# A change to a kernel

A Trainium2 kernel in raw Bass. Each change is traced through the code before it is run; then its result is given, and at the end why.

## The inputs

From the reference program:

~~~python
D_MODEL = 1024
BATCH = 1
SEQ = 256
DEPTH = 1
PLE_DIM = 256
MLA_HEADS = 8
MLA_NOPE_DIM = 64
MLA_ROPE_DIM = 32
MLA_V_DIM = 64
Q_LORA_RANK = 384
KV_LORA_RANK = 256
SB_HEADS = 8
SB_HEAD_DIM = 64
MLA_WIDTH = MLA_HEADS * MLA_V_DIM
SB_WIDTH = SB_HEADS * SB_HEAD_DIM
MIX_WIDTH = MLA_WIDTH + SB_WIDTH
IN_SPLITS = (Q_LORA_RANK,
             Q_LORA_RANK + KV_LORA_RANK,
             Q_LORA_RANK + KV_LORA_RANK + MLA_ROPE_DIM,
             Q_LORA_RANK + KV_LORA_RANK + MLA_ROPE_DIM + SB_WIDTH,
             Q_LORA_RANK + KV_LORA_RANK + MLA_ROPE_DIM + 2 * SB_WIDTH)
IN_COLS = Q_LORA_RANK + KV_LORA_RANK + MLA_ROPE_DIM + 3 * SB_WIDTH
ROPE_THETA = 10000.0
Q_BLOCK = 128
N_EXPERTS = 32
TOP_K = 4
D_FF = 1024
SWIGLU_LIMIT = 7.0
SWIGLU_ALPHA = 1.702
EXPERT_BLOCK = 128
RMS_EPS = 1e-6
MAX_POS_OFFSET = 4096
N_ATTN_HEADS = 8
HEAD_DIM = 64
D_ATTN = N_ATTN_HEADS * HEAD_DIM
MOBA_BLOCK = 256
MOBA_TOPK = 3
Q_CHUNK = 16
N_BUCKETS = 32
MAX_DISTANCE = 128
def setup_inputs(seed=0):
    out = dict(first_inputs(seed))
    for name, value in second_inputs(seed + 1).items():
        if name != "x":
            out[name + "_2"] = value
    return out
def setup_inputs(seed=0):
    import zlib
    import numpy as np
    out = dict(_drawn_inputs(seed))
    spreads = {}
    factors = {'b_gu': 8.0,
     'b_dn': 8.0,
     'g_ple': 6.768,
     'b_r_2': 23.438,
     'b_i_2': 8.0,
     'b_conv_ffn_2': 3.468}
    for name, (base, spread) in spreads.items():
        noise = np.random.default_rng([zlib.crc32(name.encode()), seed]).standard_normal(out[name].shape)
        drawn = base * np.exp(spread * noise) if base else spread * noise
        out[name] = __import__('jax').numpy.asarray(drawn.astype(out[name].dtype))
    for name, factor in factors.items():
        out[name] = (out[name] * factor).astype(out[name].dtype)
    return out
~~~

## The kernel

This version passes the check below. Parts that the changes do not touch are left out, as marked.

~~~python
import math
from contextlib import ExitStack
import numpy as np
import concourse.bass as bass
from concourse import mybir
F32 = mybir.dt.float32
F32R = mybir.dt.float32r
I32 = mybir.dt.int32
U32 = mybir.dt.uint32
ALU = mybir.AluOpType
ACT = mybir.ActivationFunctionType
AX = mybir.AxisListType
P = 128
T = 256
D = 1024
KD = D // P
NE = 32
CAP = 64
# ... lines 19 to 21 left out
EPS = 1e-6
# ... lines 23 to 27 left out
class Queue:
    def __init__(self, sem):
        self.sem, self.items, self.n = sem, [], 0
    def __call__(self, fn, *waits, sig=True):
        self.items.append((flat(waits), fn, sig))
        self.n += sig
        return (self.sem, self.n) if sig else None
    def last(self):
        return (self.sem, self.n)
    def emit(self, eng):
        seen = {}
        for waits, fn, sig in self.items:
# ... lines 40 to 46 left out
    def raw(self, fn, *waits):
        self.items.append((flat(waits), fn, False))
class Round:
    def __init__(self, sem):
        self.sem, self.items, self.n = sem, [], 0
    def __call__(self, fn, *waits, sig=1):
        self.items.append((flat(waits), fn, sig))
        self.n += sig
        return (self, self.n)
    def emit(self, eng, i):
        seen = {}
        for waits, fn, sig in self.items:
# ... lines 59 to 65 left out
def flat(waits):
    out = []
    for w in waits:
        if w is None:
            continue
        if isinstance(w, list):
            out += flat(w)
        else:
            out.append(w)
    return out
# ... lines 76 to 88 left out
def build_program(nc, I, out, stop=None):
    ctx = ExitStack()
    with ctx:
# ... lines 92 to 100 left out
        arena = sb("arena", [P, 18432])
        W = sb("W", [P, 2, 2, SLOTW], F32R)
        X = sb("X", [P, 2, KD, T], F32R)
        xin = (X[:, 0], X[:, 1])
        ident = sb("ident", [P, P])
        cols = sb("cols", [P, 264])
        msk = sb("msk", [P, 3, T])
        sm = sb("sm", [P, 320])
        wr = sb("wr", [P, KD, NE])
        posi = sb("posi", [P, 2], I32)
        ps = ctx.enter_context(nc.psum_tensor("ps", [P, 8, 512], F32))
        skew = nc.dram_tensor("skew", [8, P, 512], F32, kind="Internal").ap()
        PE = Queue(sem("s_pe"))
        A = Queue(sem("s_act"))
        V = Queue(sem("s_dve"))
        G = Queue(sem("s_pool"))
        SP = Queue(sem("s_sp"))
# ... lines 118 to 126 left out
        def dma(q, name, dst, src, *waits):
            s = sem(name)
            q(lambda e: e.dma_start(dst, src).then_inc(s, 16), *waits, sig=False)
            return (s, 16)
# ... lines 131 to 136 left out
        def load(src, cols_n, **shape):
# ... lines 138 to 140 left out
            dst = places[i][:, 0:cols_n]
            if shape:
                dst = dst.rearrange("p (a b) -> p a b", **shape)
# ... lines 144 to 150 left out
        def landed(n):
            return (slot_sem[loads[n][2]], 16 * loads[n][4])
        def mm(o, l, r, start, stop, *waits, sig=False):
            return PE(lambda e: e.matmul(o, l, r, start=start, stop=stop), *waits, sig=sig)
        def tr(o, i, *waits, sig=False):
            n = i.shape[0]
            return PE(lambda e: e.transpose(o, i, ident[0:n, 0:n]), t_ident, *waits, sig=sig)
        def act(o, i, f, *waits, **kw):
            return A(lambda e: e.activation(o, i, f, **kw), *waits)
        def vcopy(o, i, *waits):
            return V(lambda e: e.tensor_copy(o, i), *waits)
        def vts(o, i, s1, s2, op0, op1, *waits):
            if op1 is None:
                return V(lambda e: e.tensor_scalar(o, i, s1, None, op0), *waits)
            return V(lambda e: e.tensor_scalar(o, i, s1, s2, op0, op1), *waits)
        def vtt(o, a, b, op, *waits):
            return V(lambda e: e.tensor_tensor(o, a, b, op), *waits)
        def vstt(o, a, s, b, op0, op1, *waits):
            return V(lambda e: e.scalar_tensor_tensor(out=o, in0=a, scalar=s, in1=b, op0=op0, op1=op1), *waits)
        def vred(o, i, op, *waits):
            return V(lambda e: e.tensor_reduce(o, i, AX.X, op), *waits)
        def vrecip(o, i, *waits):
            return V(lambda e: e.reciprocal(o, i), *waits)
        bank_free = [None] * 8
# ... lines 175 to 198 left out
        rows = {}
        small = [[], [], [], []]
        used = [0, 0, 0, 0]
        def rowload(tile, name, src, n, q=G):
# ... lines 203 to 215 left out
        col0 = (0, 88, 176, 77)
        def col(name, k=0):
            tile, r = rows[name]
            c = col0[tile] + r + k
            return cols[:, c:c + 1]
# ... lines 221 to 227 left out
        brt = sm[:, 16:48]
        t_brt = dma(G, "d_brt", brt, bc(I["b_router"], [P, 32]))
# ... lines 230 to 252 left out
        L_gu, L_dn = {}, {}
# ... lines 254 to 264 left out
        take_turns([i for i in turn["order"][first:] + turn["order"][:first] if i < NSLOT])
# ... lines 266 to 273 left out
        L2_up = [cload(wup, half * 2816 + i * 256) for i in range(11) for half in range(2)]
        L2_dn = [kload(I["w_down_2"][0], 2 * j, 2, 0, 1024) for j in range(11)]
        ss = sm[:, 112:116]
        rs = sm[:, 116:120]
        rn = [0]
        def rstd(parts, *waits, c0=0):
            ts = []
            for c, (src, junk, n) in enumerate(parts, c0):
                ts.append(act(junk, src, ACT.Square, *waits, accum_out=ss[:, c:c + 1]))
            tv = []
            for c, (src, junk, n) in enumerate(parts, c0):
                tv.append(vts(rs[:, c:c + 1], ss[:, c:c + 1], 1.0 / n, EPS, ALU.mult, ALU.add, ts[c - c0]))
# ... lines 286 to 298 stand in the diff
        busy = [None, None]
        def splitter(order, first=1):
            todo, parts = list(order), {}
            def more():
                i = len(parts)
# ... lines 304 to 310 left out
                a = act(hi, w, ACT.Copy, landed(n), busy[b])
                freed[n] = vtt(lo, w, hi.bitcast(F32), ALU.subtract, a)
                parts[n] = (hi, lo, freed[n], b)
            def done(n, tok):
                busy[parts[n][3]] = tok
                more()
            for _ in range(first):
                more()
            return parts, done, more
        def mm3(o, x, w, start, stop, waits, wide, sig=False):
            pairs = ((x[0], w[0]), (x[0], w[1]), (x[1], w[0])) if wide else ((w[0], x[0]), (w[0], x[1]), (w[1], x[0]))
            for i, (l, r) in enumerate(pairs):
                tok = mm(o, l, r, start and i == 0, stop and i == 2, waits if i == 0 else [], sig=sig and i == 2)
            return tok
        def to_parts(src, hi, lo, k0, nk, gain, waits, free):
            toks = []
            for k in range(0, nk, 2):
                b = nb()
                m = min(2, nk - k)
                for j in range(m):
                    for t in range(2):
                        last = tr(ps[:, b, j * T + t * P:j * T + (t + 1) * P],
                                  src[:, t, (k0 + k + j) * P:(k0 + k + j + 1) * P],
                                  waits, bank_free[b], sig=(j == m - 1 and t == 1))
                for j in range(m):
                    a = act(hi[:, k + j, :], ps[:, b, j * T:(j + 1) * T], ACT.Copy, last, t_cols, free, scale=gain(k + j))
                for j in range(m):
                    tk = vstt(lo[:, k + j, :], ps[:, b, j * T:(j + 1) * T], gain(k + j), hi[:, k + j, :].bitcast(F32),
                              ALU.mult, ALU.subtract, a)
                bank_free[b] = tk
                toks.append(tk)
            return toks
        def rows_parts(x, ks, where, ncols, waits, parts, done, before=(), width=512):
            nn = -(-ncols // width)
            bs = [[nb() for _ in range(nn)] for _ in range(2)]
# ... lines 346 to 361 left out
        def columns_parts(x, s, m, bank_ap, waits, parts):
            hi, lo, ready, _ = parts[s]
            c = slice(m * P, (m + 1) * P)
            for k in range(KD):
                tok = mm3(bank_ap, [y[:, k, :] for y in x], (hi[:, k, c], lo[:, k, c]), k == 0, k == KD - 1,
                          [waits, ready], False, sig=(k == KD - 1))
            return tok
        def to_columns(src, dst, k0, nk, gain, waits, free):
            toks = []
            for k in range(0, nk, 2):
                b = nb()
                m = min(2, nk - k)
                for j in range(m):
                    for t in range(2):
                        last = tr(ps[:, b, j * T + t * P:j * T + (t + 1) * P],
                                  src[:, t, (k0 + k + j) * P:(k0 + k + j + 1) * P],
                                  waits, bank_free[b], sig=(j == m - 1 and t == 1))
                if (k // 2) % 2 == 0:
                    for j in range(m):
                        tk = vts(dst[:, k + j, :], ps[:, b, j * T:(j + 1) * T], gain(k + j), None, ALU.mult, None,
                                 last, t_cols, free)
                else:
                    for j in range(m):
                        tk = act(dst[:, k + j, :], ps[:, b, j * T:(j + 1) * T], ACT.Copy, last, t_cols, free,
                                 scale=gain(k + j))
                bank_free[b] = tk
                toks.append(tk)
            return toks
        def rows_product(xT, nk, slots, per, ncols, waits):
            width = min(512, ncols)
            nn = -(-ncols // width)
            bs = [[nb() for _ in range(nn)] for _ in range(2)]
            last = None
            for k in range(nk):
                s = slots[k // per]
                w = slot(s, (per, ncols))
                for t in range(2):
                    for n in range(nn):
# ... lines 400 to 403 left out
                        tok = mm(ps[:, b, 0:c1 - n * width], xT[:, k, t * P:(t + 1) * P], w[:, k % per, n * width:c1],
                                 k == 0, end, waits, landed(s), bank_free[b] if k == 0 else None, sig=end or free)
# ... lines 406 to 409 left out
        def columns_product(xT, slots, per, ncols, m, bank_ap, waits, sig):
            for k in range(KD):
                w = slot(slots[k // per], (per, ncols))
                tok = mm(bank_ap, w[:, k % per, m * P:(m + 1) * P], xT[:, k, :], k == 0, k == KD - 1,
                         waits, landed(slots[k // per]), sig=(k == KD - 1))
# ... lines 415 to 423 left out
        SM = ar(9216, 3072)
# ... lines 425 to 435 left out
        t_u = norm_rows(h, u, u, [(0, D)], t_x)
        parts, done, ahead = splitter(L_a + L_qk + L_v + L_uq + [L_ukv])
        t_cols = stage_columns(3)
        t_uT = to_parts(u, *xin, 0, KD, lambda k: col("g_attn", k), t_u, None)
        ahead()
        bs = [[nb(), nb()] for _ in range(2)]
# ... lines 442 to 474 left out
        for i, s in enumerate(L_qk):
            dst = (qsT, ksT)[i // 2][:, 2 * (i % 2):2 * (i % 2) + 2, :]
# ... lines 477 to 486 left out
        def rope(x1, x2, o1, o2, c, s, tmp1, tmp2, *waits):
            a = vtt(tmp1, x2, s, ALU.mult, *waits)
            b_ = vtt(tmp2, x1, s, ALU.mult, *waits)
# ... lines 490 to 516 left out
        for tile in (0, 1, 2):
            t_cols = [t_cols, stage_columns(tile)]
        b0, b1, last = pair_scores(qsT, ksT, t_qsk)
# ... lines 520 to 550 left out
        bs, last = rows_parts(xin, range(KD), lambda k: (L_v[k // 4], k % 4), 512, lambda k: t_uT, parts,
# ... lines 552 to 560 left out
        bank_free[rb] = act(R8, ps[0:8, rb, :], ACT.Copy, t_rb)
        t_skew = dma(G, "d_skew", skew, bc(R8.unsqueeze(1), [8, P, 512]), bank_free[rb])
        t_w = [act(zl[0][1], zl[0][1], ACT.Exp, t_sum[0])]
        bs, last = rows_parts(xin, (0, 1, 2), lambda k: (L_uq[k // 2], k % 2), 768, lambda k: t_cT[k // 2], parts, done,
# ... lines 565 to 572 left out
        bs, last = rows_parts(xin, (3, 4), lambda k: (L_ukv, k - 3), 1024, lambda k: t_cT[k // 2], parts, done)
# ... lines 574 to 583 left out
        for t in range(2):
            t_k.append(vcopy(kh[:, t, :, 64:96], bc(prow[:, t, 640:672].unsqueeze(1), [P, 8, 32]), t_kr, t_in))
            for c in range(2):
                b = bs[t][c]
                src = ps[:, b, :].rearrange("p (h d) -> p h d", h=4)
# ... lines 589 to 591 left out
        def heads_to_columns(src, dst, waits):
            toks = []
            for hd in range(0, 8, 2):
                b = nb()
                for j in range(2):
                    for t in range(2):
                        last = tr(ps[0:96, b, j * T + t * P:j * T + (t + 1) * P],
                                  src[:, t, (hd + j) * 96:(hd + j + 1) * 96], waits, bank_free[b],
# ... lines 600 to 607 left out
        for hd in range(8):
# ... lines 609 to 613 left out
        for hd in range(8):
# ... lines 615 to 621 left out
        for j in range(2):
            bank_free[bm0[j]] = vstt(S0[:, 4 * j:4 * j + 4, :], ps[:, bm0[j], :].rearrange("p (a b) -> p a b", a=4), MLS,
                                     bc(msk[:, 0, P:T].unsqueeze(1), [P, 4, P]), ALU.mult, ALU.add, last0, t_msk, sm_free)
            t_s0.append(bank_free[bm0[j]])
        for j in range(4):
            bank_free[bm1[j]] = vstt(S1[:, 2 * j:2 * j + 2, :], ps[:, bm1[j], :].rearrange("p (a b) -> p a b", a=2), MLS,
                                     bc(msk[:, 0, :].unsqueeze(1), [P, 2, T]), ALU.mult, ALU.add, t_m1[2 * j + 1], t_msk, sm_free)
            t_s1.append(bank_free[bm1[j]])
        mx = sm[:, 120:136]
        rsum = sm[:, 136:152]
        def softmax(buf, w0, w1):
            x = []
            for t, (st, w) in enumerate(zip(halves(buf), (w0, w1))):
                m = vred(mx[:, 8 * t:8 * t + 8], st, ALU.max, w)
                m = vts(mx[:, 8 * t:8 * t + 8], mx[:, 8 * t:8 * t + 8], -1.0, None, ALU.mult, None, m)
                for hd in range(8):
                    c = 8 * t + hd
                    x.append(act(st[:, hd, :], st[:, hd, :], ACT.Exp, m, bias=mx[:, c:c + 1], accum_out=rsum[:, c:c + 1]))
            return x, x[-1]
        def weigh_columns(buf, order, PT, waits, ptfree, engines):
            s0, s1 = halves(buf)
            blocks = [(hd, s0[:, order(hd), :]) for hd in range(8)]
            for hd in range(8):
                blocks += [(8 + hd, s1[:, order(hd), 0:P]), (8 + hd, s1[:, order(hd), P:T])]
            toks = [None] * 24
            for g in range(0, 24, 4):
                b = nb()
                for j in range(4):
                    last = tr(ps[:, b, j * P:(j + 1) * P], blocks[g + j][1], waits(blocks[g + j][0]), bank_free[b], sig=(j == 3))
                o = PT[:, g * P:(g + 4) * P]
                if engines[(g // 4) % len(engines)] is A:
                    bank_free[b] = act(o, ps[:, b, :], ACT.Copy, last, ptfree)
                else:
                    bank_free[b] = vcopy(o, ps[:, b, :], last, ptfree)
                for j in range(4):
                    toks[g + j] = bank_free[b]
            return toks, last
        def weigh_values(PT, v, toks, vwaits):
# ... lines 660 to 662 left out
            for hd in range(8):
                t0 = mm(ps[:, bo[0], hd * 64:hd * 64 + 64], pt[:, hd, :], vv[:, 0, hd, :], True, True,
                        toks[hd], bank_free[bo[0]], vwaits, sig=(hd == 7))
            for hd in range(8):
                o = ps[:, bo[1], hd * 64:hd * 64 + 64]
                mm(o, pt[:, 8 + 2 * hd, :], vv[:, 0, hd, :], True, False, toks[8 + 2 * hd], bank_free[bo[1]])
                t1 = mm(o, pt[:, 9 + 2 * hd, :], vv[:, 1, hd, :], False, True, sig=(hd == 7))
# ... lines 670 to 674 left out
        t_e, t_r = softmax(SM, t_s0, t_s1)
# ... lines 676 to 679 left out
        t_r = vrecip(rsum, rsum, t_r)
        junk = ar(8192, 2, 512)
# ... lines 682 to 686 left out
        parts, done, ahead = splitter([L_o[j] for j in (2, 3, 0, 1)])
        bo, t_mv = weigh_values(PT, vm, tk, t_vm)
        t_ms = to_parts(sbh, X[:, 0, 4:8], X[:, 1, 4:8], 0, 4, lambda k: col("g_out_sb", k), t_sn, None)
        ahead()
        t_m = []
        for t in range(2):
            o = mlh[:, t].rearrange("p (h d) -> p h d", h=8)
            i = ps[:, bo[t], :].rearrange("p (h d) -> p h d", h=8)
            bank_free[bo[t]] = vtt(o, i, bc(rsum[:, 8 * t:8 * t + 8].unsqueeze(2), [P, 8, 64]), ALU.mult, t_mv[t], t_r)
            t_m.append(bank_free[bo[t]])
        t_mn = norm_rows(mlh, mlh, junk, [(0, 512)], t_m)
        t_mm = []
        def latent_half():
            t_mm.extend(to_parts(mlh, *xin, 0, 4, lambda k: col("g_out_mla", k), t_mn, None))
        bs, last = rows_parts(xin, (4, 5, 6, 7, 0, 1, 2, 3), lambda k: (L_o[k // 2], k % 2), 1024,
                              lambda k: t_ms[k // 2 - 2] if k >= 4 else t_mm[k // 2], parts, done, {0: latent_half})
        t_h = []
        for t in range(2):
            for n in range(2):
                b = bs[t][n]
                hs = h[:, t, n * 512:(n + 1) * 512]
                bank_free[b] = vtt(hs, hs, ps[:, b, :], ALU.add, last)
# ... lines 709 to 715 stand in the diff
            for n, (dst, src, i, before, _) in enumerate(loads):
                if n == L_pp and stop != "attn":
                    q.raw(lambda e: most.__setitem__(q, e.value_load(over, min_val=0, max_val=T - 1)), t_over)
                    rounds(q, OD)
                if before is not None and before not in freed:
                    break
                w = [freed[before]] if before is not None else [arena_free if i >= NSLOT else None]
# ... lines 723 to 729 stand in the diff
                SP.emit(e)
            @block.gpsimd
            def _(e):
                G.emit(e)
            @block.scalar
# ... lines 735 to 740 left out
            def _(e):
                PE.emit(e)
        if stop == "attn":
            return run(finish([t_h, t_wr, t_brt]))
        posm = sm[:, 160:224].rearrange("p (t e) -> p t e", t=2)
        gate = sm[:, 224:288].rearrange("p (t e) -> p t e", t=2)
        t_sb = [PE.last(), V.last(), A.last()]
        Sr = X[:, :, :, :].rearrange("p a k t -> p (a k t)").rearrange("p (t e s) -> p t e s", t=2, e=NE)
        GTr = W[:, :, :, :].rearrange("p a b n -> p (a b n)").rearrange("p (e t) -> p e t", e=NE)
        S, GT = Sr.bitcast(F32), GTr.bitcast(F32)
        bgu = ar(0, 2048)
        xg = [ar(2048 + 2048 * i, KD, 4 * CAP) for i in range(2)]
        glu, lin, sig, actv = (ar(6144 + 512 * i, 512) for i in range(4))
        uTp = ar(8192, KD, T)
        actT = [ar(8192 + 512 * i, 4, P) for i in range(2)]
        yb = [ar(9216 + 512 * i, 512) for i in range(2)]
        lg = ar(10240, 2, NE)
# ... lines 758 to 768 left out
        bdn = ar(11136, D)
        Sg = msk[:, 0:2, :].rearrange("p t (e c s) -> p t e c s", e=2, c=2)
        t0 = G(lambda e: e.memset(tri, 1.0), t_sb)
        t_tri = G(lambda e: e.affine_select(out=tri, in_=tri, compare_op=ALU.is_ge, fill=0.0, base=0,
                                            pattern=[[1, P]], channel_multiplier=-1), t0)
        t_i32 = G(lambda e: e.iota(i32, [[1, NE]], base=0, channel_multiplier=0, allow_small_or_imprecise_dtypes=True))
# ... lines 775 to 783 stand in the diff
                last = mm(ps[:, bl[t], 0:NE], uTp[:, k, t * P:(t + 1) * P], wr[:, k, :], k == 0, k == KD - 1,
# ... lines 785 to 791 stand in the diff
        x = act(e8, e8, ACT.Exp, a)
        a = vcopy(f8, i8, t_m8)
        o = vtt(oh, bc(i32.unsqueeze(1).unsqueeze(1), [P, 2, 4, NE]), bc(f8[:, :, 0:4].unsqueeze(3), [P, 2, 4, NE]),
                ALU.is_equal, a, t_i32, t_sb)
        a = vred(z8, e8, ALU.add, x)
        a = vrecip(z8, z8, a)
        a = vtt(e8, e8, bc(z8.unsqueeze(2), [P, 2, 4]), ALU.mult, a)
        a = vtt(oh, oh, bc(e8.unsqueeze(3), [P, 2, 4, NE]), ALU.mult, a, o)
        t_g = vred(gate, oh.rearrange("p t j e -> p t e j"), ALU.add, a)
        t_mk = vts(mk, gate, 0.0, None, ALU.is_gt, None, t_g)
# ... lines 802 to 804 left out
        last = mm(ps[:, b, NE:2 * NE], tri, mk[:, 1, :], False, True, sig=True)
        t = vtt(posm, ps[:, b, 0:2 * NE].rearrange("p (t e) -> p t e", t=2), mk, ALU.mult, last)
        bank_free[b] = t
        t_pm = vts(posm, posm, -1.0, None, ALU.add, None, t)
        t_S = []
        for j in range(8):
            c = slice(4 * j, 4 * j + 4)
            t_S.append(vtt(Sr[:, :, c, :], bc(iota.unsqueeze(1).unsqueeze(1), [P, 2, 4, CAP]),
                           bc(posm[:, :, c].unsqueeze(3), [P, 2, 4, CAP]), ALU.is_equal, t_pm, t_iota, t_sb))
        Y = [[0, 1], [2, 3]]
        GB, LB, DB, TB = 4, 5, 6, 7
        t_xg = {}
        gu_tok = {}
        def gather(j, i, bank):
            dst = xg[j % 2]
            for a in range(2):
                k = 2 * i + a
                for t in range(2):
                    last = mm(ps[:, bank, a * 256:(a + 1) * 256], u[:, t, k * P:(k + 1) * P], S[:, t, 4 * j:4 * j + 4, :],
                              t == 0, t == 1, t_S[j], bank_free[bank], sig=(t == 1 and a == 1))
            for a in range(2):
                k = 2 * i + a
                bank_free[bank] = act(dst[:, k, :], ps[:, bank, a * 256:(a + 1) * 256], ACT.Copy, last,
                                      [gu_tok[4 * j - 5]] if j >= 2 else None, scale=col("g_moe", k))
            t_xg.setdefault(j, []).append(bank_free[bank])
# ... lines 830 to 849 left out
        def place_columns(i):
            c = slice(2 * i, 2 * i + 2)
            ts = [vcopy(Sg[:, t], bc(S[:, t, c, :].unsqueeze(2), [P, 2, 2, CAP]), t_S[i // 2], state.get("sg"), t_sb)
                  for t in range(2)]
            for j in range(2):
                for t in range(2):
                    a = tr(ps[:, TB, j * T + t * P:j * T + (t + 1) * P], Sg[:, t, j].rearrange("p c s -> p (c s)"), ts,
# ... lines 857 to 863 left out
            bank_free[DB] = vcopy(gs[:, c], ps[:, DB, 0:2], g)
            t_gs.append(bank_free[DB])
            bank_free[TB] = act(GTr[:, c, :], ps[:, TB, :].rearrange("p (a b) -> p a b", a=2), ACT.Copy, a, t_sb)
            t_GT.append(bank_free[TB])
        t_act, t_aT, t_yb, t_dn, t_sc2 = {}, {}, {}, {}, {}
        def experts_up(e):
            x = xg[(e // 4) % 2]
            c0 = (e % 4) * CAP
# ... lines 872 to 883 stand in the diff
            for half, bank in ((0, GB), (1, LB)):
                for c in range(2):
                    mm(ps[c * 64:c * 64 + 64, bank, :], bc(ident[:, e:e + 1], [P, CAP]),
                       bgu[:, half * D + c * 512:half * D + (c + 1) * 512], True, False, t_bgu, bank_free[bank])
        def experts_act(e):
            tok = gu_tok[e]
            tg = vts(glu, ps[:, GB, :], 7.0, None, ALU.min, None, tok)
            bank_free[GB] = tg
            t_sg = act(sig, glu, ACT.Sigmoid, tg, scale=1.702)
            tl = vts(lin, ps[:, LB, :], 7.0, -7.0, ALU.min, ALU.max, tok)
            bank_free[LB] = tl
            ta = vstt(lin, lin, 1.0, glu, ALU.add, ALU.mult, tl, tg)
            t_act[e] = vtt(actv, lin, sig, ALU.mult, ta, t_sg, t_aT.get(e - 1))
        def experts_turn(e):
            for j in range(4):
                last = tr(ps[:, TB, j * P:(j + 1) * P], actv[:, j * P:(j + 1) * P], t_act[e], bank_free[TB], sig=(j == 3))
            t_aT[e] = bank_free[TB] = act(actT[e % 2], ps[:, TB, :].rearrange("p (j m) -> p j m", j=4), ACT.Copy, last,
                                          t_dn.get(e - 2))
        def experts_down(e):
            for kk in range(KD):
                w = slot(L_dn[e][kk // 2], (2, D))
                a = actT[e % 2][:, kk % 4, (kk // 4) * 64:(kk // 4) * 64 + 64]
                for c in range(2):
                    tok = mm(ps[c * 64:c * 64 + 64, DB, :], a, w[:, kk % 2, c * 512:(c + 1) * 512], kk == 0, kk == KD - 1,
                             t_aT[e], landed(L_dn[e][kk // 2]), bank_free[DB], sig=(c == 1 and kk % 2 == 1))
                if kk % 2:
                    freed[L_dn[e][kk // 2]] = tok
            t_dn[e] = tok
            t_yb[e] = bank_free[DB] = act(yb[e % 2], ps[:, DB, :], ACT.Copy, tok, t_sc2.get(e - 2), t_gs[e // 2],
                                          scale=gs[:, e:e + 1])
        def experts_scatter(e):
            for t in range(2):
                for c in range(2):
                    tok = mm(ps[:, Y[t][c], :], GT[c * 64:c * 64 + 64, e, t * P:(t + 1) * P], yb[e % 2][c * 64:c * 64 + 64, :],
# ... lines 918 to 927 stand in the diff
            experts_act(e)
            if e % 2 == 0:
                place_columns(e // 2)
            if e // 4 + 1 < NE // 4:
                gather(e // 4 + 1, e % 4, TB)
# ... lines 933 to 939 left out
        t_h = []
        for t in range(2):
            for c in range(2):
                hs = h[:, t, c * 512:(c + 1) * 512]
                bank_free[Y[t][c]] = vtt(hs, hs, ps[:, Y[t][c], :], ALU.add, t_sc2[NE - 1])
                t_h.append(bank_free[Y[t][c]])
# ... lines 946 to 987 left out
        ox = [OA(lambda e, i, k=k: e.activation(xo[:, k, :], ps[:, GB, k * CAP:(k + 1) * CAP], ACT.Copy,
                                                scale=col("g_moe", k)), a) for k in range(KD)]
# ... lines 990 to 992 left out
        for half, bank in ((0, GB), (1, LB)):
# ... lines 994 to 1037 left out
        t_h = [V(lambda e: e.memset(sm[:, 298:299], 0.0))]
        t_pend = PE(lambda e: e.transpose(ps[0:1, TB, 0:P], m1, ident[:, :]), bank_free[TB])
        t_aend = A(lambda e: e.activation(sm[:, 299:300], m1, ACT.Copy))
        t_end = [t_h, t_pend, t_aend]
        bank_free[TB] = t_pend
# ... lines 1043 to 1046 left out
        gfin = ar(5120, 1024)
        Bb, PT3 = ar(0, 3072), ar(0, 3072)
        wbd = [ar(3072 + 512 * i, 4, P) for i in range(2)]
        S2 = ar(4096, 3072)
        q2, k2 = ar(7168, 4, T), ar(8192, 4, T)
        rg, ig = ar(7168, 4, T), ar(8192, 4, T)
        gmix, gffn = ar(9216, 1024), ar(10240, 1024)
        v2 = ar(11264, 2, 512)
        xr, gr, xc = (ar(12288 + 1024 * i, 4, T) for i in range(3))
        junk = ar(15360, 2, D)
        pp = ar(12288, 2, D)
        def gain_row(name, g, src, *waits):
            return dma(G, name, g, bc(src, [P, D]), *waits)
        t_moe = [gu_tok[NE - 1]]
        t_p = dma(G, "d_p", prow2, I["p"][0, 0].rearrange("(t p) d -> p t d", p=P), t_moe)
        t_gfin = gain_row("d_gfin", gfin, I["g_final"].rearrange("(a d) -> a d", a=1), t_moe)
# ... lines 1063 to 1065 left out
        t_wz = G(lambda e: e.memset(ar(3072, 1024), 0.0), t_end)
        t_B = [dma(G, "d_B0", B0, skewed(255, P), t_end, t_skew),
               dma(G, "d_B1", B1, skewed(127, T), t_end, t_skew)]
        t_wbd = []
        for i, n in enumerate(("w_r_2", "w_i_2")):
            v = I[n][0].rearrange("(j s) c d -> s c j d", s=2)
            for s2 in range(2):
# ... lines 1073 to 1080 stand in the diff
        for k in range(2):
            for t in range(2):
                last = tr(ps[:, b, k * T + t * P:k * T + (t + 1) * P], prow2[:, t, k * P:(k + 1) * P], t_p, bank_free[b],
# ... lines 1084 to 1090 stand in the diff
                b = bp[t][n]
                bank_free[b] = act(pp[:, t, n * 512:(n + 1) * 512], ps[:, b, :], ACT.Copy, last2, t_end)
                t_pp.append(bank_free[b])
        ahead()
        prime(ACT.Sigmoid)
        bs, last = rows_parts(xin, range(KD), lambda k: (L_pg[k // 2], k % 2), 1024, lambda k: t_uT[k // 2], parts, done)
        t_h = []
# ... lines 1098 to 1112 stand in the diff
            dst = dsts[i // 2][:, 2 * (i % 2):2 * (i % 2) + 2, :]
            b = nb()
            for m in range(2):
                tk = columns_parts(xin, s, m, ps[:, b, m * T:(m + 1) * T], [t_uT, bank_free[b]], parts)
            done(s, tk)
            bank_free[b] = act(dst, ps[:, b, :].rearrange("p (a b) -> p a b", a=2), ACT.Copy, tk, t_ple)
# ... lines 1119 to 1121 left out
        S0, S1 = halves(S2)
        B0v = B0.rearrange("p (i s) k -> p s i k", s=2)
        B1v = B1.rearrange("p (i s) k -> p s i k", s=2)
        t_s = [[], []]
        for par in range(2):
            bank_free[b0[par]] = vstt(S0[:, 4 * par:4 * par + 4, :], ps[:, b0[par], :].rearrange("p (a b) -> p a b", a=4),
                                      SBS, B0v[:, par], ALU.mult, ALU.add, t_scores, t_B, t_ple)
            t_s[0].append(bank_free[b0[par]])
        for par in range(2):
            for i in range(2):
                b = b1[par][i]
                bank_free[b] = vstt(S1[:, 4 * par + 2 * i:4 * par + 2 * i + 2, :],
                                    ps[:, b, :].rearrange("p (a b) -> p a b", a=2), SBS,
                                    B1v[:, par, 2 * i:2 * i + 2], ALU.mult, ALU.add, t_scores, t_B, t_ple)
                t_s[1].append(bank_free[b])
        tx = [two_columns(i, s, (xr, gr)) for i, s in enumerate(L2_xg[:2])]
        t_xc = []
        for c in range(4):
            a = vts(xc[:, c, :], xr[:, c, :], col("w_conv_lru_2", 12 + c), col("b_conv_lru_2", c), ALU.mult, ALU.add, tx[c // 2],
                    t_ple)
            for d in (1, 2, 3):
# ... lines 1143 to 1150 stand in the diff
            for c in range(0, 4, 2):
                b = nb()
                for j in range(2):
                    tk = mm(ps[:, b, j * T:(j + 1) * T], wbd[g][:, c + j, :], xc[:, c + j, :], True, True, t_wbd, t_xc[c + j],
                            bank_free[b], sig=(j == 1))
                for j in range(2):
                    a = act(dst[:, c + j, :], ps[:, b, j * T:(j + 1) * T], ACT.Sigmoid, tk, t_scores, bias=col(bias, c + j))
                bank_free[b] = a
                t_gr.append(a)
        bs, last = rows_parts(xin, range(KD), lambda k: (L2_v[k // 4], k % 4), 512, lambda k: t_uT, parts, done)
        t_proj = last
        t_v = []
# ... lines 1163 to 1188 stand in the diff
        for t in range(2):
            rv = rsum[:, 8 * t:8 * t + 8].rearrange("p (s i) -> p i s", s=2)
            o = o2[:, t, :].rearrange("p (i s d) -> p i s d", i=4, s=2)
            i = ps[:, bo[t], :].rearrange("p (i s d) -> p i s d", i=4, s=2)
            bank_free[bo[t]] = vtt(o, i, bc(rv.unsqueeze(3), [P, 4, 2, 64]), ALU.mult, last, t_r2, t_uT)
            t_o.append(bank_free[bo[t]])
        t_aT2 = []
        for k in range(0, 4, 2):
# ... lines 1197 to 1202 left out
            a = act(X[:, 0, k:k + 2, :], i, ACT.Copy, a, t_proj)
            bank_free[b] = vtt(X[:, 1, k:k + 2, :], i, X[:, 0, k:k + 2, :].bitcast(F32), ALU.subtract, a, t_proj)
            t_aT2.append(bank_free[b])
        a = vtt(ig, ig, xc, ALU.mult, t_gr)
        a = vtt(ig, ig, tv_, ALU.mult, a, t_sq)
        t_lr = []
        for c in range(4):
            t = V(lambda e, c=c: e.tensor_tensor_scan(xr[:, c, :], av[:, c, :], ig[:, c, :], 0.0, ALU.mult, ALU.add),
                  a, t_a, t_xc)
            t = vtt(xr[:, c, :], xr[:, c, :], gr[:, c, :], ALU.mult, t, t_gl)
            x = act(X[:, 0, 4 + c, :], xr[:, c, :], ACT.Copy, t, t_proj)
# ... lines 1214 to 1234 stand in the diff
        t_u = norm_rows(h, u, u, [(0, D)], t_h, c0=2)
        t_uT = to_parts(u, *xin, 0, KD, lambda k: col("g_pre_ffn_2", k), t_u, last)
        fT = ar(0, 22, T)
        tmp = [ar(5632 + 256 * i, T) for i in range(8)]
        t_tmp = [None] * 8
        t_f = []
        def taps(c):
            return col("w_conv_ffn_2", c), col("w_conv_ffn_2", 44 + c), col("w_conv_ffn_2b", c), col("b_conv_ffn_2", c)
# ... lines 1243 to 1255 stand in the diff
            pend = []
            for half in range(2):
                for m in range(2):
                    c = 2 * i + m
                    y = (4 * (i % 2)) + 2 * half + m
                    pend.append(conv_tile(L2_up[2 * i + half], m, 22 * half + c, tmp[y], [t_tmp[y], t_pv]))
            for m in range(2):
                y = 4 * (i % 2) + m
                a = act(tmp[y + 2], tmp[y + 2], ACT.Gelu_apprx_tanh, pend[2 + m])
                t = vtt(fT[:, 2 * i + m, :], tmp[y], tmp[y + 2], ALU.mult, a, pend[m], t_pv)
# ... lines 1266 to 1278 stand in the diff
            hi, lo, ready, _ = parts[s]
            for t in range(2):
                for n in range(2):
                    c = slice(n * 512, (n + 1) * 512)
                    last = mm3(ps[:, bs[t][n], :], [y[:, k % 8, t * P:(t + 1) * P] for y in xin],
                               (hi[:, k % 2, c], lo[:, k % 2, c]), k == 0, k == 21,
                               [t_fp[k], ready, bank_free[bs[t][n]]], True, sig=(t == 1 and n == 1))
            t_free[k % 8] = last
            if k + 6 < 22:
                inner_parts(k + 6)
# ... lines 1289 to 1295 stand in the diff
        'w_router', 'b_router', 'w_gu', 'b_gu', 'w_dn', 'b_dn', 'g_ple', 'w_ple_gate', 'w_ple_proj', 'g_final',
        'g_pre_mix_2', 'w_in_2', 'rel_bias_2', 'w_conv_lru_2', 'b_conv_lru_2', 'w_r_2', 'b_r_2', 'w_i_2', 'b_i_2',
        'lam_2', 'w_out_2', 'g_post_mix_2', 'g_pre_ffn_2', 'w_up_2', 'w_conv_ffn_2', 'b_conv_ffn_2', 'w_down_2',
        'g_post_ffn_2']
def kernel(**inputs):
# ... lines 1301 to 1307 left out
    for name, a in given.items():
        arrays[f"in_{name}_dram"] = a
        aps[name] = nc.dram_tensor(f"in_{name}_dram", a.shape, mybir.dt.from_np(a.dtype), kind="ExternalInput").ap()
    out = nc.dram_tensor("out_0_dram", (1, T, D), F32, kind="ExternalOutput").ap()
# ... lines 1312 to 1314 left out
~~~

## The check

Each version is built for the chip and then run in the instruction-level simulator with its race detector on. The run must end, and the outputs must be finite and agree with the reference within bounds. A version can fail by a data race, a semaphore race, a deadlock, NaN or inf, wrong values, a read of memory that it has not written, or a refusal by the build. The simulator fills memory that was never written with NaN and refuses most reads of bytes that still belong to an earlier tile.

## Change 1, to the kernel above

~~~diff
--- before.py
+++ after.py
@@ -286,13 +286,13 @@
             n = len(parts)
             t = act(rs[:, c0:c0 + n], rs[:, c0:c0 + n], ACT.Sqrt, tv)
             return vrecip(rs[:, c0:c0 + n], rs[:, c0:c0 + n], t)
-        def norm_rows(src, dst, junk, groups, *waits, c0=0):
+        def norm_rows(src, dst, junk, groups, *waits, c0=0, want=False):
             parts = [(src[:, t, a:b], junk[:, t, a:b], b - a) for a, b in groups for t in range(2)]
             t_r = rstd(parts, *waits, c0=c0)
             toks = []
             for c, (a, b, t) in enumerate(((a, b, t) for a, b in groups for t in range(2)), c0):
                 toks.append(vts(dst[:, t, a:b], src[:, t, a:b], rs[:, c:c + 1], None, ALU.mult, None, t_r))
-            return toks
+            return (toks, t_r) if want else toks
         def prime(f):
             state["primed"] += 1
             act(sm[:, state["primed"]:state["primed"] + 1], onec, f, t_one)
@@ -709,7 +709,11 @@
                 t_h.append(bank_free[b])
         t_mT = t_mm
         def finish(waits, src=h):
-            return dma(SP, "d_out", out[0].rearrange("(t p) d -> p t d", p=P), src[:, :, :], waits)
+            waits = flat(waits)
+            o = out[0].rearrange("(t p) d -> p t d", p=P)
+            if len(waits) != 4:
+                return [dma(SP, "d_out", o, src[:, :, :], waits)]
+            return [dma(SP, f"d_out{t}", o[:, t, :], src[:, t, :], waits[2 * t:2 * t + 2]) for t in range(2)]
         def run(done):
             q = Queue(SP.sem)
             q.items = list(SP.items[:NX])
@@ -723,7 +727,7 @@
                 q(lambda e, d=dst, s_=src, sm_=slot_sem[i]: e.dma_start(d, s_).then_inc(sm_, 16), w, sig=False)
             q.items += SP.items[NX:]
             SP.items = q.items
-            SP.items.append(([done], lambda e: e.wait_ge(*done), False))
+            SP.items.append((done[:-1], lambda e: e.wait_ge(*done[-1]), False))
             block = ctx.enter_context(nc.Block())
             @block.sync
             def _(e):
@@ -775,9 +779,9 @@
         t_bz = G(lambda e: e.memset(bgu, 0.0))
         t_bgu = dma(G, "d_bgu", bgu[0:NE, :], I["b_gu"][0], t_bz)
         t_bdn = dma(G, "d_bdn", bdn[0:NE, :], I["b_dn"][0])
-        t_u = norm_rows(h, u, u, [(0, D)], t_h, t_mT)
+        t_u, t_r = norm_rows(h, u, u, [(0, D)], t_h, t_mT, want=True)
         prime(ACT.Exp)
-        t_uT = to_columns(u, uTp, 0, KD, lambda k: col("g_moe", k), t_u, t_sb)
+        t_uT = to_columns(h, uTp, 0, KD, lambda k: col("g_moe", k), t_h, t_sb)
         bl = [nb(), nb()]
         for k in range(KD):
             for t in range(2):
@@ -785,7 +789,7 @@
                           t_uT[k // 2], t_wr, bank_free[bl[t]] if k == 0 else None, sig=(k == KD - 1))
         t_m8 = []
         for t in range(2):
-            a = bank_free[bl[t]] = vtt(lg[:, t, :], ps[:, bl[t], 0:NE], brt, ALU.add, last, t_brt, t_sb)
+            a = bank_free[bl[t]] = vstt(lg[:, t, :], ps[:, bl[t], 0:NE], rs[:, t:t + 1], brt, ALU.mult, ALU.add, last, t_r, t_brt, t_sb)
             a = V(lambda e, t=t: e.max(v8[:, t, :], lg[:, t, :]), a)
             t_m8.append(V(lambda e, t=t: e.max_index(i8[:, t, :], v8[:, t, :], lg[:, t, :]), a))
         a = vtt(e8, v8[:, :, 0:4], bc(v8[:, :, 0:1], [P, 2, 4]), ALU.subtract, t_m8)
@@ -872,12 +876,14 @@
             if e:
                 experts_bias(e)
             for k in range(KD):
+                if e == 0 and k % 2 == 0 and k < 6:
+                    gather(0, k // 2 + 1, k // 2 + 1)
                 w = slot(L_gu[e][k])
                 for half, bank in ((0, GB), (1, LB)):
                     for c in range(2):
                         tok = mm(ps[c * 64:c * 64 + 64, bank, :], x[:, k, c0:c0 + CAP],
                                  w[:, half * D + c * 512:half * D + (c + 1) * 512], False, k == KD - 1,
-                                 t_xg[e // 4], landed(L_gu[e][k]), sig=(half == 1 and c == 1))
+                                 t_xg[e // 4] if e else t_xg[0][k // 2], landed(L_gu[e][k]), sig=(half == 1 and c == 1))
                 freed[L_gu[e][k]] = tok
             gu_tok[e] = tok
         def experts_bias(e):
@@ -918,10 +924,20 @@
                              False, e == NE - 1, t_yb[e], t_GT[e // 2], sig=(t == 1 and c == 1))
             t_sc2[e] = tok
         experts_bias(0)
-        for i in range(4):
-            gather(0, i, i)
+        gather(0, 0, 0)
+        lam0, lam1 = sm[:, 288:292], sm[:, 292:296]
+        def decay():
+            lam = cols[:, col0[0] + rows["lam_2"][1]:col0[0] + rows["lam_2"][1] + 4]
+            a = act(lam0, lam, ACT.Abs, t_cols)
+            a = act(lam0, lam0, ACT.Exp, a, scale=-1.0)
+            a = act(lam0, lam0, ACT.Ln, a, bias=1.0)
+            b_ = vts(lam1, lam, -1.0, 0.0, ALU.mult, ALU.max, t_cols)
+            a = vtt(lam0, lam0, lam1, ALU.add, a, b_)
+            return vts(lam0, lam0, -8.0, None, ALU.mult, None, a)
         for e in range(NE):
             experts_up(e)
+            if e == 1:
+                t_lam = decay()
             if e == 0:
                 first_sums()
                 t_over = longest()
@@ -1073,8 +1089,7 @@
                 t_wbd.append(dma(G, f"d_{n}{s2}", wbd[i][64 * s2:64 * s2 + 64, :, 64 * s2:64 * s2 + 64], v[s2], t_wz))
         t_gmix = gain_row("d_gmix", gmix, I["g_post_mix_2"], t_end)
         t_gffn = gain_row("d_gffn", gffn, I["g_post_ffn_2"], t_end)
-        prime(ACT.Sqrt)
-        t_u = norm_rows(h, u, u, [(0, D)], t_h, t_end)
+        t_r = rstd([(h[:, t, :], junk[:, t, :], D) for t in range(2)], t_h, t_end)
         busy[:] = [t_pend, t_pend]
         parts, done, ahead = splitter(L_pg + L2_qk + L2_xg + L2_v + L2_o + L2_up + L2_dn)
         b = nb()
@@ -1084,7 +1099,7 @@
                           t_end, sig=(k == 1 and t == 1))
         t_pT = bank_free[b] = act(pT, ps[:, b, :].rearrange("p (a b) -> p a b", a=2), ACT.Copy, last)
         bp, last2 = rows_product(pT, 2, [L_pp], 2, 1024, t_pT)
-        t_uT = to_parts(u, *xin, 0, KD, lambda k: col("g_ple", k), t_u, t_pend)
+        t_uT = to_parts(h, *xin, 0, KD, lambda k: col("g_ple", k), t_h, t_pend)
         t_pp = []
         for t in range(2):
             for n in range(2):
@@ -1098,15 +1113,16 @@
         for t in range(2):
             for n in range(2):
                 us, hs = u[:, t, n * 512:(n + 1) * 512], h[:, t, n * 512:(n + 1) * 512]
-                a = bank_free[bs[t][n]] = act(us, ps[:, bs[t][n], :], ACT.Sigmoid, last, t_uT)
+                a = bank_free[bs[t][n]] = act(us, ps[:, bs[t][n], :], ACT.Sigmoid, last, t_uT, t_r,
+                                                  scale=rs[:, t:t + 1])
                 a = vtt(us, us, pp[:, t, n * 512:(n + 1) * 512], ALU.mult, a, t_pp)
                 t_h.append(vtt(hs, hs, us, ALU.add, a))
-        t_r = rstd([(h[:, t, :], junk[:, t, :], D) for t in range(2)], t_h, t_end)
-        t_h = [vstt(h[:, t, :], h[:, t, :], rs[:, t:t + 1], gfin, ALU.mult, ALU.mult, t_r, t_gfin) for t in range(2)]
+        t_r = rstd([(h[:, t, :], junk[:, t, :], D) for t in range(2)], t_h, t_end, c0=2)
+        t_h = [vstt(h[:, t, :], h[:, t, :], rs[:, 2 + t:3 + t], gfin, ALU.mult, ALU.mult, t_r, t_gfin) for t in range(2)]
         if stop == "ple":
             done_ = finish([t_h, t_B, t_wbd, t_gmix, t_gffn])
             return run(done_)
-        t_u = norm_rows(h, u, u, [(0, D)], t_h, c0=2)
+        t_u = norm_rows(h, u, u, [(0, D)], t_h)
         t_uT = to_parts(u, *xin, 0, KD, lambda k: col("g_pre_mix_2", k), t_u, last)
         t_ple = [t_r, t_uT]
         def two_columns(i, s, dsts):
@@ -1143,8 +1159,6 @@
                 a = vstt(xc[:, c, d:], xr[:, c, 0:T - d], col("w_conv_lru_2", (3 - d) * 4 + c), xc[:, c, d:],
                          ALU.mult, ALU.add, a)
             t_xc.append(a)
-        t_e, t_r2 = softmax(S2, *t_s)
-        t_r2 = vrecip(rsum, rsum, t_r2)
         tx += [two_columns(2 + i, s, (xr, gr)) for i, s in enumerate(L2_xg[2:])]
         t_gr = []
         for g, (dst, bias) in enumerate(((rg, "b_r_2"), (ig, "b_i_2"))):
@@ -1163,26 +1177,19 @@
         for t in range(2):
             bank_free[bs[t][0]] = act(v2[:, t, :], ps[:, bs[t][0], :], ACT.Copy, last, t_ple)
             t_v.append(bank_free[bs[t][0]])
+        t_e, t_r2 = softmax(S2, *t_s)
+        t_r2 = vrecip(rsum, rsum, t_r2)
         uf = u[:, :, :].rearrange("p t d -> p (t d)")
         av, tv_ = (uf[:, 1024 * i:1024 * i + 1024].rearrange("p (c t) -> p c t", c=4) for i in range(2))
         o2 = junk[:, 0, :].rearrange("p (t d) -> p t d", t=2)
         tk, _ = weigh_columns(S2, parity, PT3, lambda i: t_e[i], [t_s], [V, A])
-        lam0, lam1 = sm[:, 288:292], sm[:, 292:296]
-        lam = cols[:, col0[0] + rows["lam_2"][1]:col0[0] + rows["lam_2"][1] + 4]
-        a = act(lam0, lam, ACT.Abs, t_cols)
-        a = act(lam0, lam0, ACT.Exp, a, scale=-1.0)
-        a = act(lam0, lam0, ACT.Ln, a, bias=1.0)
-        b_ = vts(lam1, lam, -1.0, 0.0, ALU.mult, ALU.max, t_cols)
-        a = vtt(lam0, lam0, lam1, ALU.add, a, b_)
-        t_lam = vts(lam0, lam0, -8.0, None, ALU.mult, None, a)
         ta = [vts(rg[:, c, :], rg[:, c, :], lam0[:, c:c + 1], None, ALU.mult, None, t_gr, t_lam) for c in range(4)]
         t_a = act(av, rg, ACT.Exp, ta, t_uT)
         t_t = act(tv_, rg, ACT.Tanh, ta, t_uT, scale=-1.0)
         t_gl = act(gr, gr, ACT.Gelu_apprx_tanh, tx)
         prime(ACT.Sqrt)
-        a = vts(rg, tv_, 1.0, None, ALU.add, None, t_t, t_a)
-        a = vrecip(rg, rg, a)
-        a = vstt(tv_, tv_, 2.0, rg, ALU.mult, ALU.mult, a)
+        a = vtt(rg, av, av, ALU.mult, t_t, t_a)
+        a = vstt(tv_, rg, 1.0, tv_, ALU.add, ALU.mult, a)
         t_sq = act(tv_, tv_, ACT.Sqrt, a)
         bo, (_, last) = weigh_values(PT3, v2, tk, t_v)
         t_o = []
@@ -1214,21 +1221,22 @@
             t_lr.append(vtt(X[:, 1, 4 + c, :], xr[:, c, :], X[:, 0, 4 + c, :].bitcast(F32), ALU.subtract, x, t_proj))
         bs, last = rows_parts(xin, range(KD), lambda k: (L2_o[k // 2], k % 2), 1024,
                               lambda k: t_aT2[k // 2] if k < 4 else t_lr[k - 4], parts, done)
-        def add_normed(bs, gb, waits, t_gb):
-            tm = []
+        def add_normed(bs, gb, waits, t_gb, c0):
+            toks = []
+            ts = [[act(junk[:, t, n * 512:(n + 1) * 512], ps[:, bs[t][n], :], ACT.Square, waits,
+                       accum_out=ss[:, 2 * t + n:2 * t + n + 1]) for n in range(2)] for t in range(2)]
             for t in range(2):
+                r = rs[:, c0 + t:c0 + t + 1]
+                a = vtt(r, ss[:, 2 * t:2 * t + 1], ss[:, 2 * t + 1:2 * t + 2], ALU.add, ts[t])
+                a = vts(r, r, 1.0 / D, EPS, ALU.mult, ALU.add, a)
+                a = vrecip(r, r, act(r, r, ACT.Sqrt, a))
                 for n in range(2):
-                    b = bs[t][n]
-                    us = u[:, t, n * 512:(n + 1) * 512]
-                    bank_free[b] = act(us, ps[:, b, :], ACT.Copy, waits) if n else vcopy(us, ps[:, b, :], waits)
-                    tm.append(bank_free[b])
-            t_r = rstd([(u[:, t, :], junk[:, t, :], D) for t in range(2)], tm)
-            toks = []
-            for t in range(2):
-                a = vstt(u[:, t, :], u[:, t, :], rs[:, t:t + 1], gb, ALU.mult, ALU.mult, t_r, t_gb)
-                toks.append(vtt(h[:, t, :], h[:, t, :], u[:, t, :], ALU.add, a))
+                    c = slice(n * 512, (n + 1) * 512)
+                    us = u[:, t, c]
+                    g = bank_free[bs[t][n]] = vstt(us, ps[:, bs[t][n], :], r, gb[:, c], ALU.mult, ALU.mult, a, t_gb)
+                    toks.append(vtt(h[:, t, c], h[:, t, c], us, ALU.add, g))
             return toks
-        t_h = add_normed(bs, gmix, [last, t_lr], t_gmix)
+        t_h = add_normed(bs, gmix, [last, t_lr], t_gmix, 0)
         if stop == "mix":
             done_ = finish([t_h, t_gffn])
             return run(done_)
@@ -1243,13 +1251,22 @@
         def conv_tile(s, m, c, y, free):
             b = nb()
             tok = columns_parts(xin, s, m, ps[:, b, 0:T], [t_uT, bank_free[b]], parts)
-            if m:
+            if m and s != L2_up[-1]:
+                done(s, tok)
+            elif m:
+                for k in range(2):
+                    inner_parts(k)
                 done(s, tok)
             w0, w1, w2_, bb = taps(c)
             a = act(y, ps[:, b, 0:T], ACT.Identity, tok, free, scale=w2_, bias=bb)
             a = vstt(y[:, 1:], ps[:, b, 0:T - 1], w1, y[:, 1:], ALU.mult, ALU.add, a)
             bank_free[b] = vstt(y[:, 2:], ps[:, b, 0:T - 2], w0, y[:, 2:], ALU.mult, ALU.add, a)
             return bank_free[b]
+        t_fp, t_free = [], [None] * 8
+        def inner_parts(k):
+            r = k % 8
+            a = act(X[:, 0, r, :], fT[:, k, :], ACT.Copy, t_f[k], t_free[r] or PE.last())
+            t_fp.append(vtt(X[:, 1, r, :], fT[:, k, :], X[:, 0, r, :].bitcast(F32), ALU.subtract, a))
         t_pv = [last, PE.last(), t_h, t_lr]
         prime(ACT.Gelu_apprx_tanh)
         for i in range(11):
@@ -1266,13 +1283,7 @@
                 t_tmp[y] = t_tmp[y + 2] = t
                 t_f.append(t)
         bs = [[nb(), nb()], [nb(), nb()]]
-        t_free = [PE.last()] * 8
-        t_fp = []
-        def inner_parts(k):
-            r = k % 8
-            a = act(X[:, 0, r, :], fT[:, k, :], ACT.Copy, t_f[k], t_free[r])
-            t_fp.append(vtt(X[:, 1, r, :], fT[:, k, :], X[:, 0, r, :].bitcast(F32), ALU.subtract, a))
-        for k in range(6):
+        for k in range(2, 6):
             inner_parts(k)
         for k in range(22):
             s = L2_dn[k // 2]
@@ -1289,7 +1300,7 @@
             if k % 2:
                 done(s, last)
         prime(ACT.Sqrt)
-        t_h = add_normed(bs, gffn, [last], t_gffn)
+        t_h = add_normed(bs, gffn, [last], t_gffn, 0)
         done_ = finish(t_h)
         run(done_)
 _INS = ['x', 'p', 'positions', 'w_in', 'g_attn', 'g_cq', 'w_uq', 'g_ckv', 'w_ukv', 'g_out_mla', 'g_out_sb', 'w_o', 'g_moe',
~~~

### Trace

1. Hunks in order.
- `norm_rows` gains `want` and can also return the rstd token.
- `finish` makes two output DMAs, `d_out0` and `d_out1`, when the flat wait list has four entries. It returns a list, and `run` waits on all of it.
- MoE router: transposes `h` rather than `u` into `uTp`; the logits take `rs[:, t]`.
- `experts_up(0)`: gathers 1 to 3 (banks 1 to 3) move into the k loop, with finer waits.
- `decay()`: `sm[:, 288:296]` is written at e == 1.
- PLE: `rstd` of `h` into `junk`, `to_parts(h, ...)`, sigmoid with `scale=rs`, second rstd at `c0=2`, next norm at columns 0 and 1.
- Mixer: softmax moves later, the lam block goes, and the 1 - a² formula changes.
- `add_normed`: reads PSUM directly, using `ss` columns 0 to 3.
- `conv_tile`: `inner_parts(0)` and `(1)` are emitted before the last `done`; `t_free` starts as None.

2. Output. `add_normed` appends tokens in the order (t0,n0), (t0,n1), (t1,n0), (t1,n1), so `flat` gives four. `waits[2 * t:2 * t + 2]` picks exactly the two adds that write `h[:, t]`. Each DMA has its own semaphore and increment of 16. `done[:-1]` is a list holding `(d_out0, 16)`, and `wait_ge(*done[-1])` takes d_out1. The Trainium skill's DMA page says only the full 16 means all data has landed, and both are awaited. The DMA of half 0 may run during V's writes of half 1, but those bytes are disjoint.

3. Router. Is it equal? RMS scaling is one factor per row, so `rs * ((h*g) @ wr) + brt` equals the old logits. `vstt(lg, ps, rs[:, t:t+1], brt, mult, add, ..., t_r, t_brt, t_sb)` has one PSUM tensor, one SBUF tensor and a [P,1] scalar, within the one-PSUM-tensor limit. The reciprocal of `rs` is awaited by `t_r`. `uTp` writes wait `t_sb` and the transposes wait `t_h`; the dropped `t_u` guarded only `u` as source. Gather still reads `u`, written before `lg`, hence before `t_S`, on V's counted semaphore.

4. Gathers in the e = 0 loop. Before: `gather(0,0,0)` sets `t_xg[0] = [x0]`. At k=0, `gather(0,1,1)` appends; the matmul waits `t_xg[0][0]`, covering xg columns 0 and 1. At k=2, i=2 on bank 2, wait index 1. At k=4, i=3 on bank 3, wait index 2. At k=6 and 7, index 3 already exists. Each token is of the a=1 copy, after the a=0 copy on the same engine's count. Can an interleaved gather clear the open GB/LB sums? Banks 4 and 5 hold those; `first_mm` clears only its own bank, so banks 1 to 3 leave them. `first_sums()` comes after `experts_up(0)`, when `bank_free[1..3]` already hold the gather copies. No PE instruction waits on a later PE instruction here. For e=1 to 3 the full four-entry list is waited.

5. `decay`. `t_cols` already includes tiles 0 to 2 by then, so `lam` is written. Chain: Abs, Exp, Ln on A, then V add and scale; `vtt` waits `a, b_`. The final token feeds `ta`. Could `sm[:, 288:296]` be overwritten between? Printed neighbours are gate 224:288 and columns 298 and 299, which are disjoint; the left-out lines may hold others, and nothing printed shows a clash.

6. PLE start. `junk` is ar(15360..17408), now written before `pp`. Its waits are `t_h, t_end`, and `t_end` has the final PE, A and V tokens, so earlier readers and writers in MoE on those engines are finished. Printed arena tenants of this stage (0..15360) do not overlap. `prow2` is filled after only `t_moe`, so a place freed by the gate/up matmuls is indicated; its declaration is left out.
X overwritten by `to_parts`: `free` is `t_pend`, and A has already passed `t_end` in `rstd`; V's `lo` waits that A copy.

7. Sigmoid. `act(us, ps, Sigmoid, last, t_uT, t_r, scale=rs[:, t:t+1])`: the projection of unnormalised `h*g_ple` times rs is the old gate argument. `u` was last read by the MoE gathers on PE; `t_uT` follows transposes queued after `t_pend`. Can later writes hit `rs[:, 0:2]` while A still reads it? The second rstd uses columns 2 and 3; the next norm's `vts` into 0 and 1 waits Square tokens that stand after the sigmoids in A's count, so the reads are complete. `h` uses `rs[:, 2 + t:3 + t]`, which matches `c0=2`.

8. Mixer. The softmax still waits `t_s`, and `weigh_columns` waits `t_e` plus `[t_s]` before PT3 overwrites B. `q2/k2` reuse by rg waits `t_scores` and S2 (4096..7168) is disjoint. Formula: t = tanh(-rg) = (1-a²)/(1+a²), so `(a²+1)*t` is 1-a². `vtt(rg, av, av, mult, t_t, t_a)` waits both A readers of rg before overwriting it. `tv_` then takes `(rg + 1) * tv_` in place, same element, and Sqrt waits it.

9. `add_normed`. Four Squares read `bs[t][n]`, one bank each, accumulating into ss 0 to 3. For t=0, `r` waits `ts[0]`, both halves, then add, scale, Sqrt, reciprocal. V then reads banks of t=0 while A may square t=1: different banks, so no collision by the PSUM page's rule. `bank_free` takes the V read, which follows A's. `junk[:, 0]` held `o2`; its PE transposes precede `last`, which the Squares wait. `us` overwrites av/tv_, last read by V before `t_lr`, with A's Sqrt awaited earlier. `gb[:, c]` and `t_gb` match. The next norm writes ss 2 and 3 only after `t_h`, which follows V's reads.

10. Last conv. `L2_up[-1]` is i=10, half=1; at m=1 its `tok` is the last reader of the old X. `t_free[0] or PE.last()` is that token, and `t_f[0]`, `t_f[1]` date from i=0. The list definitions precede the loop, so the closure resolves. Then k=2..5 use the same PE token. In the down loop, k=0 calls `inner_parts(6)`: `t_free[6]` is None, so the wait is k=0's product, which of the `t_fp` tokens depends on `t_fp[0]` only; k=1 likewise with 7. At k=2, `inner_parts(8)` takes slot 0 with `t_free[0]` from k=0. At k=15, `inner_parts(21)` takes slot 5 with `t_free[5]` from k=13. No cycle.
Does moving `done` after the two parts starve the split? `busy` gets the same `tok`; the two A copies wait only that token and old `t_f`, so `more()` proceeds.

11. No printed access lacks an ordering and the formulas agree with the old ones. The riskiest new access is the early Square into `junk` at 15360, closed by its `t_end` wait; `sm[:, 288:296]` rests partly on left-out lines. The forecast is a pass.

Verdict before the run: it passes the check (chance of passing: 86 in 100).

### Result

The version failed with a data race.

~~~text
RaceCondition: Single-core race (core 0)
READ(arena) without proper synchronization with prior op WRITE(arena) which is Activation instruction #371, but this READ is only synchronized with Activation instructions through #368.
Prior Instruction I-1828 : ACT Activation out=[dt.float32@arena_set+4608:[[18432, 128], [1, 128]], dt.float32@sm_set+140:[[320, 128], [1, 1]]] in=[dt.float32@arena_set+4608:[[18432, 128], [1, 128]], dt.float32@sm_set+124:[[320, 128], [1, 1]], 1, 0] func=ActivationFunctionType.Exp  update:S[s_act]++1
Current Instruction I-7958 :  PE Matmult wait:S[s_act]>=368 out=[dt.float32@ps_set+3200:[[4096, 128], [1, 128]]] in=[dt.float32@ident_set:[[128, 128], [1, 128]], dt.float32@arena_set+4608:[[18432, 128], [1, 128]]] start_tensor_calc=True stop_tensor_calc=True is_transpose=True tile_size=(128, 128) tile_position=(0, 0) 
~~~

## Trying a fix

The PE transpose reads `arena` from 4608 after `s_act` 368; Activation #371 writes it. S2 starts at 4096, so this is slice 4 of `S0`; columns 124 and 140 (`mx` 120+4, `rsum` 136+4) confirm `t_e[4]`. Eight consecutive Exps make `t_e[1]` #368. `weigh_columns` pairs head 1's number with slice `order(1)`, so `parity(1)` is 4, yet `lambda i: t_e[i]` waits for slice 1. The change moved `softmax(S2, *t_s)` to just before this call; the old place put `columns_parts`, the gate matmuls and `rows_parts` between, whose waits likely covered the Exps. The wait must name the slice read, in both halves: `i - i % 8 + parity(i % 8)`. Mending this call leaves the other, left-out callers' numbering alone.

~~~diff
--- before.py
+++ after.py
@@ -1183,5 +1183,5 @@
         av, tv_ = (uf[:, 1024 * i:1024 * i + 1024].rearrange("p (c t) -> p c t", c=4) for i in range(2))
         o2 = junk[:, 0, :].rearrange("p (t d) -> p t d", t=2)
-        tk, _ = weigh_columns(S2, parity, PT3, lambda i: t_e[i], [t_s], [V, A])
+        tk, _ = weigh_columns(S2, parity, PT3, lambda i: t_e[i - i % 8 + parity(i % 8)], [t_s], [V, A])
         ta = [vts(rg[:, c, :], rg[:, c, :], lam0[:, c:c + 1], None, ALU.mult, None, t_gr, t_lam) for c in range(4)]
         t_a = act(av, rg, ACT.Exp, ta, t_uT)
~~~

Each transpose now waits for the Exp that wrote its own slice, in both row halves; head 1 waits for #371. All these tokens exist before the PE instructions are queued, and the Exps wait for no such transpose, so no cycle arises. Counts and space stay the same. The remaining risk is a later fault that this race hid, in `add_normed`, the last conv or the output; their printed orderings hold, so a pass is likely. Chance of passing: 88 in 100.

The patched version passed the check.

The run confirms that the per-slice wait is enough under the race detector; the patched version was not run on a chip. It does not test what covered the Exps before the change: "likely covered" partly guesses at left-out bodies. The patch cures the fault with only the order needed. It keeps softmax where the change put it, gives up no part of the change, and lets the other callers stand.

## Why change 1 failed

Engines are ordered only by semaphores, as the Trainium skill's architecture page has it, so a wait must reach the exp that wrote the block read. Before the change PE had likely met later ACT counts through the splits and bank waits between softmax and `weigh_columns`; those bodies are partly left out. A chip could be harmed too: PE could transpose scores not yet exponentiated (not run).

The trace in hindsight. Step 8 fell short: "`weigh_columns` waits `t_e` plus `[t_s]` before PT3 overwrites B". The order over B holds, but the step assumed that waiting on some entry of `t_e` covers the slot read, and never paired the index in `waits(...)` with the index in `s0[:, order(hd), :]`. It also did not ask what the old position of softmax had supplied.

The printed code showed both indices. `softmax` makes one token per slot, in slot order. Slots are filled by `S0[:, 4 * par:4 * par + 4, :]`, and the output view `"p (i s d) -> p i s d"` against `"p (s i) -> p i s"` makes head 1 slot 4. The body of `parity` is not printed, but those layouts show the order it has to give.

Step 11 called the early Square into `junk` the riskiest access; the moved softmax was riskier. Its "No printed access lacks an ordering" was false, since the transpose of slot 4 was not ordered after the exp that writes it. Step 9 also erred, without harm, in "V then reads banks of t=0 while A may square t=1": all four Squares are queued on A before the Sqrt for t=0, and V's reads of those banks wait for the reciprocal of that Sqrt.

To carry over. When a change moves a producer nearer to its consumer, check that each wait reaches the token of the slot it guards, especially through a permutation, because work formerly between them may have hidden a wrong token.
